# A change to a kernel

A Trainium2 kernel in Tile for eight cores. Each change is traced through the code before it is run; then its result is given, and at the end why.

## The inputs

From the reference program:

~~~python
D_MODEL = 1024
BATCH = 1
SEQ = 1024
DEPTH = 1
DSA_HEADS = D_MODEL // 128
DSA_HEAD_DIM = 64
DSA_LATENT = D_MODEL // 8
IDX_HEADS = 4
IDX_DIM = 32
TOPK_MAX = 256
DIFF_HEADS = D_MODEL // 256
DIFF_QK_DIM = 64
DIFF_V_DIM = 2 * DIFF_QK_DIM
DSA_OUT = DSA_HEADS * DSA_HEAD_DIM
DIFF_OUT = DIFF_HEADS * DIFF_V_DIM
MIX_WIDTH = DSA_OUT + DIFF_OUT
IN_SPLITS = (DSA_HEADS * DSA_HEAD_DIM,
             DSA_LATENT,
             IDX_HEADS * IDX_DIM,
             IDX_DIM,
             IDX_HEADS,
             DIFF_HEADS * 2 * DIFF_QK_DIM,
             DIFF_HEADS * 2 * DIFF_QK_DIM,
             DIFF_HEADS * DIFF_V_DIM)
IN_WIDTH = sum(IN_SPLITS)
Q_BLOCK = 128
N_GROUPS = 4
EXPERTS_PER_GROUP = 8
N_EXPERTS = N_GROUPS * EXPERTS_PER_GROUP
EXPERT_TOPK = 2
D_EXPERT = D_MODEL // 4
EPS = 1e-6
kernel_name = "hybrid_dsa_diffattn_hmoe_block"
_drawn_inputs = setup_float32
def setup_float32(seed: int = 0) -> dict:
    key = jax.random.key(0)
    ks = jax.random.split(key, 26)
    f32 = jnp.float32
    D = D_MODEL
    def nrm(k, shape, std):
        return jax.random.normal(k, shape, f32) * std
    def gain(k, shape):
        return 1.0 + 0.05 * jax.random.normal(k, shape, f32)
    return {
        "x": nrm(ks[0], (BATCH, SEQ, D), 1.0),
        "c": nrm(ks[1], (BATCH, D), 1.0),
        "w_ada": nrm(ks[2], (DEPTH, D, 6 * D), 0.5 * D ** -0.5),
        "b_ada": nrm(ks[3], (DEPTH, 6 * D), 0.02),
        "g_attn": gain(ks[4], (DEPTH, D)),
        "w_in": nrm(ks[5], (DEPTH, D, IN_WIDTH), D ** -0.5),
        "g_kv": gain(ks[6], (DEPTH, DSA_LATENT)),
        "w_uk": nrm(ks[7], (DEPTH, DSA_HEADS, DSA_LATENT, DSA_HEAD_DIM), DSA_LATENT ** -0.5),
        "w_uv": nrm(ks[8], (DEPTH, DSA_HEADS, DSA_LATENT, DSA_HEAD_DIM), DSA_LATENT ** -0.5),
        "lam_q1": nrm(ks[9], (DEPTH, DIFF_QK_DIM), 0.1),
        "lam_k1": nrm(ks[10], (DEPTH, DIFF_QK_DIM), 0.1),
        "lam_q2": nrm(ks[11], (DEPTH, DIFF_QK_DIM), 0.1),
        "lam_k2": nrm(ks[12], (DEPTH, DIFF_QK_DIM), 0.1),
        "g_sub": gain(ks[13], (DEPTH, DIFF_V_DIM)),
        "w_out": nrm(ks[14], (DEPTH, MIX_WIDTH, D), MIX_WIDTH ** -0.5),
        "g_moe": gain(ks[15], (DEPTH, D)),
        "w_group": nrm(ks[16], (DEPTH, D, N_GROUPS), D ** -0.5),
        "b_group": nrm(ks[17], (DEPTH, N_GROUPS), 0.01),
        "w_router": nrm(ks[18], (DEPTH, D, N_EXPERTS), D ** -0.5),
        "b_router": nrm(ks[19], (DEPTH, N_EXPERTS), 0.01),
        "w_gate": nrm(ks[20], (DEPTH, N_EXPERTS, D, D_EXPERT), D ** -0.5),
        "w_up": nrm(ks[21], (DEPTH, N_EXPERTS, D, D_EXPERT), D ** -0.5),
        "w_down": nrm(ks[22], (DEPTH, N_EXPERTS, D_EXPERT, D), D_EXPERT ** -0.5),
        "g_final": gain(ks[23], (D,)),
    }
def setup_float32(seed=0):
    import zlib
    import numpy as np
    out = dict(_drawn_inputs(seed))
    spreads = {}
    factors = {'g_kv': 7.386,
     'lam_q1': 8.0,
     'lam_k1': 8.0,
     'lam_k2': 43.744,
     'g_sub': 5.134,
     'g_moe': 3.457,
     'b_group': 8.0,
     'b_router': 8.0,
     'lam_q2': 8.0}
    for name, (base, spread) in spreads.items():
        noise = np.random.default_rng([zlib.crc32(name.encode()), seed]).standard_normal(out[name].shape)
        drawn = base * np.exp(spread * noise) if base else spread * noise
        out[name] = __import__('jax').numpy.asarray(drawn.astype(out[name].dtype))
    for name, factor in factors.items():
        out[name] = (out[name] * factor).astype(out[name].dtype)
    return out
def setup_inputs():
    return {k: jnp.asarray(v).astype(jnp.bfloat16) for k, v in setup_float32(0).items()}
~~~

## The kernel

This version passes the check below. Parts that the changes do not touch are left out, as marked.

~~~python
import ml_dtypes
import numpy as np
import concourse.bass as bass
import concourse.tile as tile
from concourse import mybir
from concourse.kernels.custom_comms.mesh import (
    tile_mesh_allgather_device,
    tile_mesh_alltoall_device,
)
F32 = mybir.dt.float32
BF = mybir.dt.bfloat16
F16 = mybir.dt.float16
I32 = mybir.dt.int32
ALU = mybir.AluOpType
AF = mybir.ActivationFunctionType
AX = mybir.AxisListType
GROUPS = [list(range(8))]
EPS = 1e-6
NB = 14
NC_ = 9
# ... lines 21 to 29 left out
def kernel(tc, ins, outs):
    nc = tc.nc
    V, S, T, G = nc.vector, nc.scalar, nc.tensor, nc.gpsimd
    out = outs[0]
    pid = nc.sync.partition_id()
    c_qtok = nc.inline_tensor(
        (8 * np.arange(128)[None, :] + np.arange(8)[:, None]).astype(np.float32), name="cst_qtok"
    )
    kt = np.broadcast_to(np.arange(1024, dtype=np.float16)[None, :], (128, 1024))
    c_kt = nc.inline_tensor(np.ascontiguousarray(kt), name="cst_ktok")
    al = np.zeros((40, 5120), np.float32)
    al[0, 0:1024] = 8 * (np.arange(1024) // 8)
    al[1, 0:1024] = np.arange(1024) % 8
    al[32:40, 0:1024] = 1.0
    for i in range(8):
        al[0:2, 1024 + 128 * i : 1152 + 128 * i] = 8.0 * 2.0 ** -(2 * (i % 4) + i // 4 + 1)
# ... lines 46 to 52 stand in the diff
    cc[:, 512] = np.arange(128)
    cc[:, 513:521] = 128 * np.arange(8)[None, :] + np.arange(128)[:, None] + 1
# ... lines 55 to 60 stand in the diff
    psA = tc.tile_pool(name="psA", bufs=2, space=bass.MemoryType.PSUM)
    psB = tc.tile_pool(name="psB", bufs=4, space=bass.MemoryType.PSUM)
    dr = tc.tile_pool(name="dr", bufs=1, space=bass.MemoryType.DRAM)
    with moe_w as mw, const as cp, psA as pa, psB as pb, dr as dp:
        def big():
            return pa.tile([128, 1024], F32, name="big")
        def one(dt=F32, n=512):
            return pb.tile([128, n], dt, name="one")
        with tc.tile_pool(name="att", bufs=1) as ap_, tc.tile_pool(name="wk", bufs=2) as wk:
# ... lines 70 to 72 left out
            pj = prj_cm.__enter__()
            ct = cp.tile([128, 1], BF, name="ct")
            nc.sync.dma_start(ct[:], ins["c"][:, :].rearrange("o p -> p o"))
            x = cp.tile([128, 1024], BF, name="x")
# ... lines 77 to 83 stand in the diff
            vecs = cp.tile([66, 128], BF, name="vecs")
            nc.scalar.dma_start(vecs[0:48, :], ins["b_ada"][0].rearrange("(j p) -> j p", p=128))
            nc.scalar.dma_start(vecs[48:56, :], ins["g_attn"][0].rearrange("(j p) -> j p", p=128))
            nc.scalar.dma_start(vecs[56:64, :], ins["g_moe"][0].rearrange("(j p) -> j p", p=128))
            nc.scalar.dma_start(vecs[64:65, :], ins["g_kv"][:, :])
            nc.scalar.dma_start(vecs[65:66, :], ins["g_sub"][:, :])
            ktok = ap_.tile([128, 1024], F16, name="ktok")
            wg = mw.tile([128, 4, 8, 512], BF, name="wg")
            wd = mw.tile([128, 4, 2, 1024], BF, name="wd")
            wa = wg[:, 0:2].rearrange("p a b c -> p (a b c)")[:, 0:6144]
# ... lines 94 to 100 left out
            alk = ap_.tile([128, 4096], BF, name="alk")
# ... lines 102 to 105 left out
            onesb = cp.tile([128, 128], BF, name="onesb")
# ... lines 107 to 111 left out
            identb = cp.tile([128, 128], BF, name="identb")
# ... lines 113 to 115 left out
            trib = cp.tile([128, 128], BF, name="trib")
# ... lines 117 to 148 left out
            pv = pb.tile([128, 66], BF, name="one")
# ... lines 150 to 152 left out
            mod0 = wk.tile([128, 48], F32, name="mod0")
            V.tensor_reduce(mod0[:], modg[:].rearrange("p r j -> p j r"), AX.X, ALU.add)
            mod = cp.tile([128, 48], F32, name="mod")
            V.tensor_tensor(mod[:], mod0[:], vT[:, 0:48], ALU.add)
            A1 = cp.tile([128, 8], F32, name="A1")
            V.scalar_tensor_tensor(A1[:], mod[:, 8:16], 1.0, vT[:, 48:56], ALU.add, ALU.mult)
            A2 = cp.tile([128, 8], F32, name="A2")
            V.scalar_tensor_tensor(A2[:], mod[:, 32:40], 1.0, vT[:, 56:64], ALU.add, ALU.mult)
            gs08 = cp.tile([128, 1], F32, name="gs08")
            V.tensor_scalar(gs08[:], vT[:, 65:66], 0.8, None, ALU.mult)
# ... lines 163 to 187 stand in the diff
                n = 0
                for k in range(8):
                    for t in range(2):
                        T.matmul(dst, cols(k), h16[:, t, k, :], start=(n == 0), stop=(n == 15))
                        n += 1
            def split(hi, lo, src):
                S.copy(hi, src)
                V.tensor_tensor(lo, src, hi, ALU.subtract)
            wik4 = pj.tile([128, 8, 4, 32], BF, name="wik4")
            V.tensor_copy(wik4[:], w_in[:, :, 768:800].unsqueeze(2).to_broadcast([128, 8, 4, 32]))
# ... lines 198 to 205 left out
            w_uv = ap_.tile([128, 8, 64], BF, name="w_uv")
            nc.sync.dma_start(w_uv[:], ins["w_uv"][0].rearrange("h c d -> c h d"))
            lamv = ap_.tile([128, 4, 64], BF, name="lamv")
            for i, n in enumerate(("lam_q1", "lam_k1", "lam_q2", "lam_k2")):
                nc.sync.dma_start(lamv[:, i, :], ins[n][0].partition_broadcast(128))
            gfin = cp.tile([128, 1024], BF, name="gfin")
            nc.sync.dma_start(gfin[:], ins["g_final"][:].partition_broadcast(128))
            rb = cp.tile([128, 36], BF, name="rb")
            nc.sync.dma_start(rb[:, 0:4], ins["b_group"][0].partition_broadcast(128))
            nc.sync.dma_start(rb[:, 4:36], ins["b_router"][0].partition_broadcast(128))
# ... lines 216 to 225 stand in the diff
            S.copy(sb1[:, 0:128], p[:, 0:128])
            for g in (32, 96):
                V.tensor_tensor(sb1[g : g + 32, 0:128], p[g : g + 32, 0:128], sb1[g : g + 32, 0:128], ALU.subtract)
            p = one()
            projT(p[:, 0:128], lambda k: w_in[:, k, 512:640])
            sq = wk.tile([128, 128], F32, name="sq")
            S.square(sq[:], p[:, 0:128])
            p2 = one()
            T.matmul(p2[:, 0:128], ones32[:], sq[:], start=True, stop=True)
            rl = wk.tile([128, 128], F32, name="rl")
# ... lines 236 to 241 left out
            K1 = kg.tile([128, 8, 384], F16, name="K1")
            tile_mesh_allgather_device(tc, K1[:], sb1[:], "R p f -> S p R f", replica_groups=GROUPS)
            iqS = ap_.tile([128, 4, 128], F16, name="iqS")
# ... lines 245 to 252 left out
            for k in range(8):
                for t in range(2):
                    T.matmul(p[:, 0:4], h16[:, t, k, :], w_in[:, k, 800:804], start=(n == 0), stop=(n == 15))
                    n += 1
            V.tensor_scalar(iw[:], p[:, 0:4], 0.5 * 32.0**-0.5, None, ALU.mult)
            sb2 = kg.tile([128, 8, 128], F16, name="sb2")
            for f in range(8):
                p = one()
                projT(p[:, 0:128], lambda k: w_in[:, k, 1316 + 128 * f : 1444 + 128 * f])
                S.copy(sb2[:, f, :], p[:, 0:128])
            K2 = kg.tile([128, 8, 1024], F16, name="K2")
# ... lines 264 to 277 stand in the diff
                if h == 0:
                    V.tensor_scalar(sc[:], rel[:].rearrange("p a b -> p (a b)"), iw[:, 0:1], None, ALU.mult)
                else:
                    V.scalar_tensor_tensor(sc[:], rel[:].rearrange("p a b -> p (a b)"), iw[:, h : h + 1], sc[:], ALU.mult, ALU.add)
            dbg(tc, "sc", sc[:])
            dq16 = ap_.tile([128, 2, 4, 128], F16, name="dq16")
            fq16 = ap_.tile([128, 4, 128], F16, name="fq16")
            for f in range(4):
                p = one()
# ... lines 287 to 293 left out
            pu = pb.tile([128, 512], BF, name="one")
# ... lines 295 to 301 left out
            for h in range(8):
                b0 = 64 * (h % 2)
                for t in range(2):
                    T.matmul(
                        pq[:, 512 * (h % 2) + 128 * (h // 2) : 512 * (h % 2) + 128 * (h // 2) + 128],
                        ukT[b0 : b0 + 64, h // 2, :],
                        dq16[b0 : b0 + 64, t, h // 2, :],
                        start=(t == 0),
                        stop=(t == 1),
                    )
            split(qa[:, 0].rearrange("p a b -> p (a b)"), qa[:, 1].rearrange("p a b -> p (a b)"), pq[:])
# ... lines 313 to 318 stand in the diff
            V.tensor_tensor(lamt[:], lamv[:, 0:4:2, :], lamv[:, 1:4:2, :], ALU.mult)
            lams = wk.tile([128, 2], F32, name="lams")
            V.tensor_reduce(lams[:], lamt[:], AX.X, ALU.add)
            lame = wk.tile([128, 2], F32, name="lame")
            S.activation(lame[:], lams[:], AF.Exp)
            nlam = cp.tile([128, 1], F32, name="nlam")
            V.tensor_tensor(nlam[:], lame[:, 1:2], lame[:, 0:1], ALU.subtract)
            V.tensor_scalar(nlam[:], nlam[:], -(0.8 - 0.6), None, ALU.add)
            yb = dp.tile([1024, 1024], BF, name="yb")
# ... lines 328 to 333 stand in the diff
                    nc.sync.dma_start(dst, src[:, e, bass.ds(pid, 1), :, :].rearrange("p o k c -> p (o k) c"))
            cbb = a2.tile([128, 1024], BF, name="cbb")
            V.tensor_scalar(cbb[:], ktok[:], qtok[:], NEG, ALU.is_gt, ALU.mult)
            c16 = a2.tile([128, 1024], F16, name="c16")
            V.tensor_scalar(c16[:], ktok[:], qtok[:], -30000.0, ALU.is_gt, ALU.mult)
            kz = a2.tile([128, 1024], F16, name="kz")
            V.tensor_scalar(kz[:], ktok[:], -1.0 / 2048, None, ALU.mult)
            D = wk.tile([128, 1], F32, name="D")
            V.tensor_reduce(D[:], sc[:], AX.X, ALU.max, apply_absolute_value=True)
            V.tensor_scalar(D[:], D[:], 1e-20, None, ALU.max)
            rD = wk.tile([128, 1], F32, name="rD")
# ... lines 345 to 377 stand in the diff
            V.tensor_scalar(jj[:], cnt[:], -1.0, 255.0, ALU.mult, ALU.add)
            oh = wk.tile([128, 8], F32, name="oh")
            V.tensor_scalar(oh[:], cst[:, 521:529], jj[:], None, ALU.is_equal)
            V.tensor_tensor(oh[:], oh[:], t8[:], ALU.mult)
            thr = wk.tile([128, 1], F32, name="thr")
# ... lines 383 to 389 stand in the diff
            wr = cp.tile([128, 8, 36], F32, name="wr")
            G.tensor_copy(wr[:], wrb[:])
            oT = ap_.tile([128, 2, 8, 128], F16, name="oT")
            Vn = a2.tile([128, 2, 8, 128], F16, name="Vn")
            Fv = a2.tile([128, 8, 4, 128], F16, name="Fv")
            def chunk(t, lo_, kc):
                return t[:, :, lo_ + 16 * kc : lo_ + 16 * kc + 16].rearrange("c r p -> c p r")
            KN = a2.tile([128, 2, 1024], F16, name="KN")
            FN = a2.tile([128, 4, 1024], F16, name="FN")
# ... lines 399 to 409 left out
                pz = pb.tile([128, 8, 128], F16, name="one")
# ... lines 411 to 413 left out
            for h in range(4):
                fvn = wk.tile([128, 1024], F16, name="fvn")
                S.copy(
# ... lines 417 to 419 left out
                pz = pb.tile([128, 8, 128], F16, name="one")
                for kc in range(8):
                    T.transpose(pz[:, kc, :], fvn[:, 128 * kc : 128 * kc + 128], ident16[:])
                V.tensor_copy(Fv[:, :, h, :], pz[:])
            kg_cm.__exit__(None, None, None)
            wo_cm = tc.tile_pool(name="wo", bufs=1, side="right")
# ... lines 426 to 431 stand in the diff
                M = wk.tile([128, 8], F32, name="M")
                for i in range(8):
                    p = big()
                    m0 = 64 * (i // 4)
                    for f in range(2):
                        o = p[:, 512 * f : 512 * (f + 1)]
                        A0 = 1024 + 1024 * kind + 128 * i
                        T.matmul(o, alk[:, A0 : A0 + 128], alk[:, 512 * f : 512 * (f + 1)], start=True, stop=False)
                        if dsa:
                            T.matmul(o, qa[:, 0, i, :], KN[:, 0, 512 * f : 512 * f + 512], start=False, stop=True)
# ... lines 442 to 454 left out
                pz = pb.tile([40, 128], BF, name="one")
                T.transpose(pz[:], Mn[:], identb[:])
                R0 = 1024 + 1024 * kind
                R = alk[:, R0 : R0 + 1024].rearrange("p (h q) -> p h q", h=8)
# ... lines 459 to 464 left out
                oln = a2.tile([128, 8, 128], F32, name="oln")
                o2 = [one(), one()]
                d2 = [one(), one()]
                for kc in range(8):
# ... lines 469 to 472 left out
                    for g in range(2):
# ... lines 474 to 480 left out
                        else:
                            for i in range(4 * g, 4 * g + 4):
                                m0 = 64 * (i // 4)
                                T.matmul(
# ... lines 485 to 489 left out
                                    skip_group_check=True,
                                )
                            T.matmul(
# ... lines 493 to 497 left out
                                skip_group_check=True,
# ... lines 499 to 501 left out
                    S.activation(
# ... lines 503 to 505 left out
                        scale=0.125,
                    )
                    for g in range(2):
# ... lines 509 to 516 left out
                        else:
                            for h in range(4):
                                T.matmul(
# ... lines 520 to 524 left out
                                    skip_group_check=True,
# ... lines 526 to 537 left out
                if dsa:
                    ol = a2.tile([128, 2, 1024], F16, name="hT")
                    split(ol[:, 0], ol[:, 1], oln[:].rearrange("p a b -> p (a b)"))
                    po = one()
                    for h in range(8):
                        b0 = 64 * (h % 2)
                        for t in range(2):
                            T.matmul(
# ... lines 546 to 550 left out
                                skip_group_check=True,
# ... lines 552 to 555 left out
                else:
                    ov = oln[:].rearrange("e (m h) q -> e m h q", h=4, m=2)
                    av = wo.tile([128, 4, 128], F32, name="av")
                    V.scalar_tensor_tensor(av[:], ov[:, 1], nlam[:], ov[:, 0], ALU.mult, ALU.add)
                    sqd = wo.tile([128, 512], F32, name="sqd")
                    S.square(sqd[:], av[:].rearrange("p a b -> p (a b)"))
                    ps = one()
                    T.matmul(ps[:], ones32[:], sqd[:], start=True, stop=True)
                    rs = wo.tile([128, 512], F32, name="rs")
# ... lines 565 to 571 stand in the diff
                    split(
                        oT[:, 0, 4:8].rearrange("p a b -> p (a b)"), oT[:, 1, 4:8].rearrange("p a b -> p (a b)"), on[:]
                    )
# ... lines 575 to 580 stand in the diff
                for k in (4, 5, 6, 7, 0, 1, 2, 3):
                    for t in range(2):
                        T.matmul(
# ... lines 584 to 589 left out
            for f in range(2):
                fs = slice(512 * f, 512 * f + 512)
                V.tensor_tensor(x2[:, fs], po[:, fs], ga[:, fs], ALU.mult)
                V.tensor_tensor(x2[:, fs], x2[:, fs], x[:, fs], ALU.add)
            dbg(tc, "x2", x2[:])
            r2 = rstd_of(x2[:], "b")
            xn2 = a2.tile([128, 1024], F32, name="xn")
            V.tensor_scalar(xn2[:], x2[:], r2[:], None, ALU.mult)
# ... lines 598 to 617 stand in the diff
            gmx = wk.tile([128, 4], F32, name="gmx")
            V.tensor_reduce(gmx[:, 0:1], lg[:, 0:4], AX.X, ALU.max)
            V.tensor_scalar(gmx[:, 1:2], gmx[:, 0:1], -1.0, None, ALU.mult)
            ge4 = wk.tile([128, 4], F32, name="ge4")
            S.activation(ge4[:], lg[:, 0:4], AF.Exp, bias=gmx[:, 1:2])
            V.tensor_reduce(gmx[:, 2:3], ge4[:], AX.X, ALU.add)
            V.reciprocal(gmx[:, 3:4], gmx[:, 2:3])
            gn = wk.tile([128, 4], F32, name="gn")
            V.tensor_scalar(gn[:], lg[:, 0:4], gmx[:, 0:1], NEG, ALU.is_lt, ALU.mult)
            em = wk.tile([128, 4, 8], F32, name="em")
# ... lines 628 to 636 left out
            dv = wk.tile([128, 4], F32, name="dv")
            V.tensor_tensor(dv[:, 0:1], e8[:, 1:2], e8[:, 0:1], ALU.subtract)
            S.activation(dv[:, 1:2], dv[:, 0:1], AF.Exp)
            V.tensor_scalar(dv[:, 2:3], dv[:, 1:2], 1.0, None, ALU.add)
            V.reciprocal(dv[:, 3:4], dv[:, 2:3])
            w12 = cp.tile([128, 2], F32, name="w12")
            V.tensor_tensor(w12[:, 0:1], dv[:, 3:4], gmx[:, 3:4], ALU.mult)
            V.tensor_tensor(w12[:, 1:2], w12[:, 0:1], dv[:, 1:2], ALU.mult)
            i8 = wk.tile([128, 8], mybir.dt.uint32, name="i8")
            V.max_index(i8[:], e8[:], emf)
# ... lines 647 to 656 stand in the diff
            V.tensor_scalar(s7[:], i8[:, 0:2], 7, None, ALU.bitwise_and)
            yix = cp.tile([128, 2], I32, name="yix")
# ... lines 659 to 709 stand in the diff
                    for r in range(8):
                        T.matmul(
                            pi[:, e : e + 1],
                            PM[:, r, 128 * e : 128 * e + 128],
                            tokid[:, r : r + 1],
# ... lines 715 to 728 stand in the diff
                for e in range(nb):
                    xe = mk.tile([128, 1024], BF, name="xe%d" % e)
                    G.indirect_dma_start(
                        out=xe[:],
                        out_offset=None,
                        in_=h2d[:],
                        in_offset=bass.IndirectOffsetOnAxis(ap=ti[:, e : e + 1], axis=0),
# ... lines 736 to 751 stand in the diff
                    for dst, c in ((pg, f), (pu_, 2 + f)):
                        for k in range(8):
                            T.matmul(dst[:, 0:n], gw(k, c), xT[:, k, :], start=(k == 0), stop=(k == 7))
                    sg_ = mk.tile([128, n], F32, name="sg_")
                    S.activation(sg_[:], pg[:, 0:n], AF.Silu)
                    V.tensor_tensor(hid[:, f], sg_[:], pu_[:, 0:n], ALU.mult)
                for b in range(nb):
                    py = big()
                    for f in range(2):
                        for k in range(2):
                            T.matmul(
                                py[:, 512 * f : 512 * f + 512],
                                hid[:, k, 128 * b : 128 * b + 128],
                                dw(k, f),
                                start=(k == 0),
                                stop=(k == 1),
                            )
                    ye = mk.tile([128, 1024], BF, name="ye")
                    V.tensor_copy(ye[:, 0:512], py[:, 0:512])
                    S.copy(ye[:, 512:1024], py[:, 512:1024])
                    G.indirect_dma_start(
                        out=yb[:],
                        out_offset=bass.IndirectOffsetOnAxis(ap=to[:, c0 + b : c0 + b + 1], axis=0),
                        in_=ye[:],
                        in_offset=None,
# ... lines 777 to 833 stand in the diff
            )
            yy = mo.tile([128, 2, 1024], BF, name="yy")
            for t in range(2):
                G.indirect_dma_start(
# ... lines 838 to 840 left out
                    in_offset=bass.IndirectOffsetOnAxis(ap=yix[:, t : t + 1], axis=0),
                )
            ys = mo.tile([128, 1024], F32, name="ys")
# ... lines 844 to 858 left out
~~~

## The check

Each version is built for the chip and then run in the instruction-level simulator with its race detector on. The run must end, and the outputs must be finite and agree with the reference within bounds. A version can fail by a data race, a semaphore race, a deadlock, NaN or inf, wrong values, a read of memory that it has not written, or a refusal by the build. The simulator fills memory that was never written with NaN and refuses most reads of bytes that still belong to an earlier tile. Tile gives a tile its slot at its first write; tiles of one tag take their slots in the order in which the code first writes them, while other ready work may be reordered; a deadlock over slots is found when the kernel is built. The race detector takes semaphore waits and drains, with what follows from them, as order. Queue order serves between TensorE's matmuls and transposes, except in the row-tile case below; on another engine it does not order a compute instruction's write after an earlier compute instruction's read, whatever the distance. It also counts as data races, when nothing orders them, two engines on one PSUM bank and 32-partition quadrant, reads included; two matmuls from different row tiles of one tiling mode into one bank and quadrant; and two Pool instructions in which different Q7 cores both read or both write the same 16 partitions, the cores being counted from each operand's start partition. A wait on an engine's compute instruction covers its earlier compute instructions. Most reads of SBUF or PSUM bytes last written under another tensor's name are refused, padding included.

## Change 1, to the kernel above

~~~diff
--- before.py
+++ after.py
@@ -46,7 +46,7 @@
         al[0:2, 2048 + 128 * i : 2176 + 128 * i] = 8.0 * 2.0 ** (-2.0 * (i % 4 + 1))
         al[32 + i, 3072 + 128 * i : 3200 + 128 * i] = 1.0
     c_al = nc.inline_tensor(al[:, 0:4096].astype(ml_dtypes.bfloat16), name="cst_alibi")
-    cc = np.zeros((128, 660), np.float32)
+    cc = np.zeros((128, 980), np.float32)
     cc[:, 0:128] = np.eye(128)
     cc[:, 128:256] = np.triu(np.ones((128, 128)), 1)
     cc[:, 256:512] = np.arange(256)[None, :]
@@ -55,6 +55,12 @@
     cc[:, 521:529] = np.arange(8)[None, :]
     cc[:, 529:545] = np.repeat(128.0 + 256 * np.arange(4), 4)[None, :]
     cc[:, 545:549] = 128 * np.arange(4)[None, :]
+    cc[:, 549:581] = (8 * np.arange(4)[None, :] + np.arange(8)[:, None]).reshape(1, 32)
+    lm = np.zeros((5, 4, 4))
+    for e in range(5):
+        lm[e, :, 0:e] = 1
+    cc[:, 581:661] = lm.reshape(1, 80)
+    cc[:, 661:917] = np.arange(512, 768)[None, :]
     c_cc = nc.inline_tensor(cc, name="cst_all")
     moe_w = tc.tile_pool(name="moew", bufs=1)
     const = tc.tile_pool(name="const", bufs=1)
@@ -77,7 +83,7 @@
             nc.sync.dma_start(
                 x[:], ins["x"][0].rearrange("(p r) d -> p r d", r=8)[:, bass.ds(pid, 1), :].rearrange("p o d -> p (o d)")
             )
-            cst = cp.tile([128, 660], F32, name="cst")
+            cst = cp.tile([128, 980], F32, name="cst")
             nc.scalar.dma_start(cst[:], c_cc[:, :])
             ident = cst[:, 0:128]
             iot = cst[:, 256:512]
@@ -163,25 +169,24 @@
             for i, (a, b) in enumerate(((1316, 1828), (1828, 2340), (0, 512), (804, 1316))):
                 V.tensor_copy(w_in[:, 0, a : a + 1], mod[:, i : i + 1])
                 nc.sync.dma_start(w_in[:, :, a:b], wsrc[:, :, a:b])
-            gd = dp.tile([24, 128], F32, name="gd")
+            gd = dp.tile([32, 128], F32, name="gd")
+            gsrc = cp.tile([128, 32], F32, name="gsrc")
             ga = cp.tile([128, 1024], F32, name="ga")
             gm = cp.tile([128, 1024], F32, name="gm")
             hT = pj.tile([128, 8, 128], F32, name="hT")
             h16 = pj.tile([128, 2, 8, 128], F16, name="h16")
             def modulate(dst, src, A, b0):
-                for j in (0, 4, 1, 5, 2, 6, 3, 7):
-                    pj_ = src[:, 128 * j : 128 * (j + 1)]
-                    if j < 4:
-                        V.tensor_scalar(
-                            dst[:, j, :], pj_, A[:, j : j + 1], mod[:, b0 + j : b0 + j + 1], ALU.mult, ALU.add
-                        )
-                    else:
-                        S.activation(
-                            dst[:, j, :], pj_, AF.Identity, bias=mod[:, b0 + j : b0 + j + 1], scale=A[:, j : j + 1]
-                        )
+                for j in range(8):
+                    S.activation(
+                        dst[:, j, :],
+                        src[:, 128 * j : 128 * (j + 1)],
+                        AF.Identity,
+                        bias=mod[:, b0 + j : b0 + j + 1],
+                        scale=A[:, j : j + 1],
+                    )
             modulate(hT, pt, A1, 0)
-            for j in (4, 0):
-                S.copy(h16[:, 0, j : j + 4], hT[:, j : j + 4])
+            for j in (0, 4):
+                V.tensor_copy(h16[:, 0, j : j + 4], hT[:, j : j + 4])
                 V.tensor_tensor(h16[:, 1, j : j + 4], hT[:, j : j + 4], h16[:, 0, j : j + 4], ALU.subtract)
             dbg(tc, "hT", hT[:])
             def projT(dst, cols):
@@ -216,10 +221,6 @@
             wrb = cp.tile([128, 8, 36], BF, name="wrb")
             nc.sync.dma_start(wrb[:, :, 0:4], ins["w_group"][0].rearrange("(k p) c -> p k c", p=128))
             nc.sync.dma_start(wrb[:, :, 4:36], ins["w_router"][0].rearrange("(k p) c -> p k c", p=128))
-            nc.sync.dma_start(gd[0:8, :].rearrange("j p -> p j"), mod[:, 16:24])
-            nc.sync.dma_start(gd[8:16, :].rearrange("j p -> p j"), mod[:, 40:48])
-            nc.sync.dma_start(ga[:], gd[0:8, :].rearrange("j p -> (j p)").partition_broadcast(128))
-            nc.sync.dma_start(gm[:], gd[8:16, :].rearrange("j p -> (j p)").partition_broadcast(128))
             sb1 = kg.tile([128, 384], F16, name="sb1")
             p = one()
             projT(p[:, 0:128], lambda k: wik4[:, k].rearrange("p a b -> p (a b)"))
@@ -264,14 +265,13 @@
             tile_mesh_allgather_device(
                 tc, K2[:], sb2[:].rearrange("p a b -> p (a b)"), "R p f -> S p R f", replica_groups=GROUPS
             )
-            IN = ap_.tile([128, 1024], F16, name="IN")
-            V.tensor_copy(IN[:].rearrange("c (p r) -> c p r", r=8), K1[:, :, 0:128].rearrange("c r p -> c p r"))
+            KI = K1[:, :, 0:128].rearrange("c r p -> c p r")
             sc = ap_.tile([128, 1024], F32, name="sc")
             for h in range(4):
                 p = big()
                 for f in range(2):
                     T.matmul(
-                        p[:, 512 * f : 512 * (f + 1)], iqS[:, h, :], IN[:, 512 * f : 512 * (f + 1)], start=True, stop=True
+                        p[:, 512 * f : 512 * (f + 1)], iqS[:, h, :], KI[:, 64 * f : 64 * (f + 1), :], start=True, stop=True
                     )
                 rel = pj.tile([128, 8, 128], F32, name=("xn", "hT")[h % 2])
                 S.activation(rel[:].rearrange("p a b -> p (a b)"), p[:], AF.Relu)
@@ -313,6 +313,9 @@
             prj_cm.__exit__(None, None, None)
             at2_cm = tc.tile_pool(name="at2", bufs=1)
             a2 = at2_cm.__enter__()
+            nc.sync.dma_start(gd[:].rearrange("j p -> p j"), gsrc[:])
+            nc.sync.dma_start(ga[:], gd[0:8, :].rearrange("j p -> (j p)").partition_broadcast(128))
+            nc.sync.dma_start(gm[:], gd[8:16, :].rearrange("j p -> (j p)").partition_broadcast(128))
             zt_ = a2.tile([128, 2048], BF, name="oln")
             V.memset(zt_[:, 0:1024], 0.0)
             lamt = wk.tile([128, 2, 64], F32, name="lamt")
@@ -328,6 +331,10 @@
             for r in range(8):
                 nc.sync.dma_start(yb[128 * r : 128 * r + 128, :], zt_[:, 0:1024])
             G.tensor_copy(wg[:, 0, 0, 0:1], K2[:, 0, 0:1])
+            G.tensor_copy(gsrc[:, 0:8], mod[:, 16:24])
+            G.tensor_copy(gsrc[:, 8:16], mod[:, 40:48])
+            G.tensor_copy(gsrc[:, 16:24], A2[:])
+            G.tensor_copy(gsrc[:, 24:32], mod[:, 24:32])
             for e in range(4):
                 for dst, n in ((wg[:, e, :, 0:256], "w_gate"), (wg[:, e, :, 256:512], "w_up"), (wd[:, e], "w_down")):
                     src = ins[n][0].rearrange("(g s) (k p) c -> p g s k c", s=8, p=128)
@@ -345,33 +352,35 @@
             V.reciprocal(rD[:], D[:])
             sg = ap_.tile([128, 1024], F16, name="IN")
             S.sign(sg[:], sc[:])
+            V.tensor_scalar(c16[:], c16[:], 3.0, None, ALU.add)
             sgc = a2.tile([128, 1024], F16, name="sgc")
             G.tensor_tensor(sgc[:], sg[:], c16[:], ALU.add)
             zt = a2.tile([128, 1024], F32, name="zt")
             V.scalar_tensor_tensor(zt[:], sc[:], 0.0, kz[:], ALU.is_equal, ALU.mult)
             V.tensor_tensor(zt[:], zt[:], sgc[:], ALU.add)
             V.scalar_tensor_tensor(sc[:], sc[:], rD[:], zt[:], ALU.mult, ALU.add)
-            s16 = a2.tile([128, 1024], F16, name="c16")
-            S.copy(s16[:], sc[:])
-            th = wk.tile([128, 1], F32, name="th")
-            V.memset(th[:], 0.0)
+            nth = wk.tile([128, 1], F32, name="nth")
+            G.memset(nth[:], -3.0)
             cnt = wk.tile([128, 1], F32, name="cnt")
+            acc = wk.tile([128, 1], F32, name="acc")
             gg = wk.tile([128, 1], F32, name="gg")
+            nb_ = wk.tile([128, 1], F32, name="nb_")
             cj = a2.tile([128, 1024], F16, name="cj")
             st = 2.01
             for i in range(NB):
-                st = st / 2 + (2.0**-11 if i == NC_ else 0.0)
-                V.tensor_scalar(cj[:], (s16 if i < NC_ else sc)[:], th[:], 0.0, ALU.is_ge, ALU.add, accum_out=cnt[:])
-                V.tensor_scalar(gg[:], cnt[:], 255.5, 2 * st, ALU.is_ge, ALU.mult)
-                V.scalar_tensor_tensor(th[:], gg[:], -st, th[:], ALU.add, ALU.add)
+                st = st / 2
+                S.activation(cj[:], sc[:], AF.Sign, bias=nth[:], accum_out=acc[:])
+                G.tensor_scalar(nb_[:], nth[:], st, None, ALU.add)
+                G.tensor_scalar(gg[:], acc[:], -513.0, 2 * st, ALU.is_ge, ALU.mult)
+                G.tensor_tensor(nth[:], nb_[:], gg[:], ALU.subtract)
             hi = wk.tile([128, 1], F32, name="hi")
             lo = wk.tile([128, 1], F32, name="lo")
-            V.tensor_scalar(hi[:], th[:], st, None, ALU.add)
-            V.tensor_scalar(lo[:], th[:], -st, None, ALU.add)
-            V.tensor_scalar(cj[:], sc[:], hi[:], 0.0, ALU.is_ge, ALU.add, accum_out=cnt[:])
+            V.tensor_scalar(hi[:], nth[:], -1.0, st, ALU.mult, ALU.add)
+            V.tensor_scalar(lo[:], nth[:], -1.0, -st, ALU.mult, ALU.add)
             wn = a2.tile([128, 1024], F32, name="zt")
-            V.tensor_scalar(wn[:], sc[:], hi[:], -1e31, ALU.is_ge, ALU.mult)
-            V.tensor_tensor(wn[:], wn[:], sc[:], ALU.add)
+            V.scalar_tensor_tensor(wn[:], sc[:], hi[:], sc[:], ALU.is_lt, ALU.mult)
+            cj2 = a2.tile([128, 1024], F16, name="c16")
+            V.tensor_scalar(cj2[:], sc[:], hi[:], 0.0, ALU.is_ge, ALU.add, accum_out=cnt[:])
             t8 = wk.tile([128, 8], F32, name="t8")
             V.max(t8[:], wn[:])
             jj = wk.tile([128, 1], F32, name="jj")
@@ -383,7 +392,7 @@
             V.tensor_reduce(thr[:], oh[:], AX.X, ALU.add)
             V.tensor_scalar(jj[:], jj[:], 7.5, lo[:], ALU.is_gt, ALU.mult)
             V.tensor_tensor(thr[:], thr[:], jj[:], ALU.add)
-            V.memset(thr[0:32, :], -3.0)
+            V.memset(thr[0:32, :], 0.0)
             mneg = a2.tile([128, 1024], BF, name="sgc")
             V.tensor_scalar(mneg[:], sc[:], thr[:], NEG, ALU.is_lt, ALU.mult)
             dbg(tc, "mneg", mneg[:])
@@ -426,6 +435,10 @@
             wo = wo_cm.__enter__()
             w_out = wo.tile([128, 8, 1024], BF, name="w_out")
             nc.sync.dma_start(w_out[:], ins["w_out"][0].rearrange("(k p) c -> p k c", p=128))
+            A2r = wo.tile([128, 1024], F32, name="A2r")
+            nc.sync.dma_start(A2r[:], gd[16:24, :].rearrange("j p -> (j p)").partition_broadcast(128))
+            s2r = ap_.tile([128, 1024], F32, name="sc")
+            nc.sync.dma_start(s2r[:], gd[24:32, :].rearrange("j p -> (j p)").partition_broadcast(128))
             def attention(kind):
                 dsa = kind == 0
                 mask = mneg if dsa else cbb
@@ -565,7 +578,7 @@
                     V.tensor_scalar(rs[:], ps[:], 1.0 / 128, EPS, ALU.mult, ALU.add)
                     S.sqrt(rs[:], rs[:])
                     V.reciprocal(rs[:], rs[:])
-                    on = wo.tile([128, 512], F32, name="on")
+                    on = wo.tile([128, 512], F32, name="sqd")
                     V.scalar_tensor_tensor(
                         on[:], av[:].rearrange("p a b -> p (a b)"), gs08[:], rs[:], ALU.mult, ALU.mult
                     )
@@ -575,6 +588,8 @@
             attention(1)
             attention(0)
             dbg(tc, "oT", oT[:].rearrange("p a b c -> p (a b c)"))
+            dm = wk.tile([128, 1], F32, name="dm")
+            S.sqrt(dm[:], alk[:, 0:1])
             po = big()
             x2 = cp.tile([128, 1024], F32, name="x2")
             for f in range(2):
@@ -598,20 +613,17 @@
             pt = big()
             for j in range(8):
                 T.transpose(pt[:, 128 * j : 128 * (j + 1)], xn2[:, 128 * j : 128 * (j + 1)], ident)
+            h2f = a2.tile([128, 1024], F32, name="oln")
+            V.scalar_tensor_tensor(h2f[:], x2[:], r2[:], A2r[:], ALU.mult, ALU.mult)
+            h2b = wo.tile([128, 1024], BF, name="h2b")
+            V.tensor_tensor(h2b[:], h2f[:], s2r[:], ALU.add)
+            h2d = dp.tile([1024, 1024], BF, name="h2d")
+            tile_mesh_allgather_device(tc, h2d[:], h2b[:], "R p d -> S (R p) d", replica_groups=GROUPS)
             h2T = a2.tile([128, 8, 128], F32, name="hT")
             modulate(h2T, pt, A2, 24)
-            h2Tb = a2.tile([128, 8, 128], BF, name="h2Tb")
-            S.copy(h2Tb[:], h2T[:])
             pl = one()
             for k in range(8):
                 T.matmul(pl[:, 0:36], h2T[:, k, :], wr[:, k, :], start=(k == 0), stop=(k == 7))
-            ph = pb.tile([128, 1024], BF, name="one")
-            for k in range(8):
-                T.transpose(ph[:, 128 * k : 128 * k + 128], h2Tb[:, k, :], identb[:])
-            h2b = cp.tile([128, 1024], BF, name="h2b")
-            V.tensor_copy(h2b[:], ph[:])
-            h2d = dp.tile([1024, 1024], BF, name="h2d")
-            tile_mesh_allgather_device(tc, h2d[:], h2b[:], "R p d -> S (R p) d", replica_groups=GROUPS)
             lg = wk.tile([128, 36], F32, name="lg")
             V.tensor_tensor(lg[:], pl[:, 0:36], rb[:], ALU.add)
             dbg(tc, "lg", lg[:])
@@ -647,10 +659,9 @@
             i8f = wk.tile([128, 2], F32, name="i8f")
             V.tensor_copy(i8f[:], i8[:, 0:2])
             gt = wk.tile([128, 32], F32, name="gt")
-            V.tensor_scalar(gt[:], iot[:, 0:32], i8f[:, 0:1], None, ALU.is_equal)
-            V.scalar_tensor_tensor(gt[:], iot[:, 0:32], i8f[:, 1:2], gt[:], ALU.is_equal, ALU.add)
-            gts = wk.tile([128, 8, 4], F32, name="gts")
-            V.tensor_copy(gts[:], gt[:].rearrange("p (g s) -> p s g", s=8))
+            V.tensor_scalar(gt[:], cst[:, 549:581], i8f[:, 0:1], None, ALU.is_equal)
+            V.scalar_tensor_tensor(gt[:], cst[:, 549:581], i8f[:, 1:2], gt[:], ALU.is_equal, ALU.add)
+            gts = gt[:].rearrange("p (s g) -> p s g", s=8)
             dbg(tc, "gt", gt[:])
             ge = cp.tile([128, 8, 4], F32, name="ge")
             s7 = wk.tile([128, 2], mybir.dt.uint32, name="s7")
@@ -659,51 +670,85 @@
             V.tensor_scalar(yix[:], s7[:], 128.0, cst[:, 512:513], ALU.mult, ALU.add)
             wo_cm.__exit__(None, None, None)
             at2_cm.__exit__(None, None, None)
-            tile_mesh_alltoall_device(tc, ge[:], gts[:], replica_groups=GROUPS)
+            tile_mesh_alltoall_device(tc, ge[:], gts, replica_groups=GROUPS)
         with tc.tile_pool(name="moe", bufs=1) as mo, tc.tile_pool(name="mk", bufs=2) as mk:
             gef = ge[:].rearrange("p r e -> p (r e)")
-            mb = mo.tile([128, 32], BF, name="mb")
-            V.tensor_copy(mb[:], gef)
-            pp = one()
-            T.matmul(pp[:, 0:32], trib[:], mb[:], start=True, stop=True)
-            T.matmul(pp[:, 32:64], onesb[:], mb[:], start=True, stop=True)
+            mb = mo.tile([128, 8, 4], BF, name="mb")
+            V.tensor_copy(mb[:], ge[:])
             tokid = mo.tile([128, 8], F16, name="tokid")
             V.tensor_copy(tokid[:], cst[:, 513:521])
+            io16 = mo.tile([128, 768], F16, name="io16")
+            V.tensor_copy(io16[:, 0:256], iot)
+            V.tensor_scalar(io16[:, 256:512], iot, 256.0, None, ALU.add)
+            V.tensor_copy(io16[:, 512:768], cst[:, 661:917])
+            pp = one()
+            rank = pp[:, 0:36].rearrange("p (r e) -> p r e", e=4)
+            T.matmul(pp[:, 0:32], trib[:], mb[:].rearrange("p r e -> p (r e)"), start=True, stop=True)
+            T.matmul(rank[:, 8, :], onesb[:], mb[:, 7, :], start=True, stop=True)
+            pp2 = one()
+            off = pp2[:, 0:36].rearrange("p (r e) -> p r e", e=4)
+            for r in range(8):
+                T.matmul(
+                    off[:, r + 1 :, :],
+                    onesb[:],
+                    mb[:, r : r + 1, :].to_broadcast([128, 8 - r, 4]),
+                    start=(r == 0),
+                    stop=True,
+                    skip_group_check=True,
+                )
             tot = mo.tile([128, 9, 4], F32, name="tot")
             V.memset(tot[:, 0, :], 0.0)
-            for r in range(8):
-                V.tensor_tensor(tot[:, r + 1, :], tot[:, r, :], pp[:, 32 + 4 * r : 36 + 4 * r], ALU.add)
-            rank = mo.tile([128, 32], F32, name="rank")
-            V.tensor_tensor(rank[:], pp[:, 0:32], tot[:, 0:8, :].rearrange("p r e -> p (r e)"), ALU.add)
-            def slots(name, off):
-                s4 = mo.tile([128, 8, 4], F32, name=name + "4")
-                V.tensor_tensor(
-                    s4[:],
-                    rank[:].rearrange("p (r e) -> p r e", e=4),
-                    off.unsqueeze(1).to_broadcast([128, 8, 4]),
-                    ALU.add,
-                )
-                V.tensor_tensor(s4[:], s4[:], ge[:], ALU.mult)
-                s1 = mo.tile([128, 8], F32, name=name)
-                V.tensor_reduce(s1[:], s4[:], AX.X, ALU.add)
-                return s1
-            lt = mo.tile([128, 32], F32, name="lt")
-            V.scalar_tensor_tensor(lt[:], rank[:], 127.5, gef, ALU.is_lt, ALU.mult)
-            first = mo.tile([128, 8], F32, name="first")
-            V.tensor_reduce(first[:], lt[:].rearrange("p (r e) -> p r e", e=4), AX.X, ALU.add)
-            any_ = mo.tile([128, 8], F32, name="any_")
-            V.tensor_reduce(any_[:], ge[:], AX.X, ALU.add)
-            sl1 = slots("sl1", cst[:, 545:549])
+            V.tensor_copy(tot[:, 1:9, :], off[:, 1:9, :])
+            rk = mo.tile([128, 8, 4], F32, name="rk")
+            V.tensor_tensor(rk[:], rank[:, 0:8, :], tot[:, 0:8, :], ALU.add)
+            tl = mo.tile([128, 16], F32, name="tl")
+            V.tensor_tensor(
+                tl[:].rearrange("p (k e) -> p k e", e=4),
+                tot[:, 8:9, :].to_broadcast([128, 4, 4]),
+                cst[:, 529:545].rearrange("p (k e) -> p k e", e=4),
+                ALU.is_gt,
+            )
+            tc5 = mo.tile([128, 5, 16], F32, name="tc5")
+            V.tensor_tensor(
+                tc5[:],
+                tl[:].unsqueeze(1).to_broadcast([128, 5, 16]),
+                cst[:, 581:661].rearrange("p (a b) -> p a b", b=16),
+                ALU.mult,
+            )
+            cum = mo.tile([128, 5], F32, name="cum")
+            V.tensor_reduce(cum[:], tc5[:], AX.X, ALU.add)
+            lt = mo.tile([128, 8, 4], F32, name="lt")
+            V.scalar_tensor_tensor(lt[:], rk[:], 127.5, ge[:], ALU.is_lt, ALU.mult)
+            ov = mo.tile([128, 4], F32, name="ov")
+            V.tensor_scalar(ov[:], cum[:, 0:4], 256.0, 384.0, ALU.mult, ALU.add)
+            dl_ = mo.tile([128, 4], F32, name="dl_")
+            V.tensor_tensor(dl_[:], cst[:, 545:549], ov[:], ALU.subtract)
+            def eb(t):
+                return t[:].unsqueeze(1).to_broadcast([128, 8, 4])
+            V.tensor_tensor(rk[:], rk[:], eb(ov), ALU.add)
+            V.tensor_tensor(rk[:], rk[:], ge[:], ALU.mult)
+            V.tensor_tensor(lt[:], lt[:], eb(dl_), ALU.mult)
+            V.tensor_tensor(rk[:], rk[:], lt[:], ALU.add)
             nf = mo.tile([128, 8], F32, name="nf")
-            V.tensor_scalar(nf[:], first[:], -30000.0, 30000.0, ALU.mult, ALU.add)
-            V.tensor_tensor(sl1[:], sl1[:], nf[:], ALU.add)
-            io16 = mo.tile([128, 512], F16, name="io16")
-            V.tensor_copy(io16[:, 0:256], iot)
-            V.tensor_scalar(io16[:, 256:512], iot, 256.0, None, ALU.add)
-            def perm(slot, w):
-                PM = mk.tile([128, 8, w], F16, name="PM")
+            V.tensor_reduce(nf[:], ge[:], AX.X, ALU.add)
+            V.tensor_scalar(nf[:], nf[:], -30000.0, 30000.0, ALU.mult, ALU.add)
+            slot = mo.tile([128, 8], F32, name="slot")
+            V.tensor_reduce(slot[:], rk[:], AX.X, ALU.add)
+            V.tensor_tensor(slot[:], slot[:], nf[:], ALU.add)
+            nit = mo.tile([128, 1], I32, name="nit")
+            V.tensor_scalar(nit[:], cum[:, 4:5], 1.0, None, ALU.max)
+            def expert_of_extra():
+                le = mk.tile([128, 4], F32, name="le")
+                V.tensor_scalar(le[:], cum[:, 1:5], 0.5, None, ALU.is_lt)
+                ee = mk.tile([128, 1], F32, name="ee")
+                V.tensor_reduce(ee[:], le[:], AX.X, ALU.add)
+                ei = mk.tile([128, 1], I32, name="ei")
+                V.tensor_scalar(ei[:], ee[:], 3.0, None, ALU.min)
+                return nc.values_load(ei[0:1, 0:1], engines=[mybir.EngineType.PE], min_val=0, max_val=3)
+            def perm(lo_, w):
+                PM = mk.tile([128, 8, w], F16, name="PM%d" % w)
                 for r in range(8):
-                    V.tensor_scalar(PM[:, r, :], io16[:, 0:w], slot[:, r : r + 1], None, ALU.is_equal)
+                    V.tensor_scalar(PM[:, r, :], io16[:, lo_ : lo_ + w], slot[:, r : r + 1], None, ALU.is_equal)
                 nb = w // 128
                 pi = one()
                 for e in range(nb):
@@ -715,14 +760,12 @@
                             start=(r == 0),
                             stop=(r == 7),
                         )
+                ti = mk.tile([128, nb], I32, name="ti%d" % w)
+                V.tensor_scalar(ti[:], pi[:, 0:nb], -1.0, 0.0, ALU.add, ALU.max)
                 tk = mk.tile([128, nb], F32, name="tk")
-                V.tensor_scalar(tk[:], pi[:, 0:nb], -1.0, 0.0, ALU.add, ALU.max)
-                ti = mk.tile([128, nb], I32, name="ti")
-                V.tensor_copy(ti[:], tk[:])
                 V.tensor_scalar(tk[:], pi[:, 0:nb], 0.0, 5000.0, ALU.is_equal, ALU.mult)
-                V.tensor_tensor(tk[:], tk[:], pi[:, 0:nb], ALU.add)
-                to = mk.tile([128, nb], I32, name="to")
-                V.tensor_scalar(to[:], tk[:], -1.0, None, ALU.add)
+                to = mk.tile([128, nb], I32, name="to%d" % w)
+                V.scalar_tensor_tensor(to[:], pi[:, 0:nb], -1.0, tk[:], ALU.add, ALU.add)
                 return ti, to
             def gather(ti, nb):
                 xs = []
@@ -736,16 +779,18 @@
                     )
                     xs.append(xe)
                 return xs
-            def ffn(xs, to, c0, gw, dw):
+            def turn(xs, name):
                 nb = len(xs)
-                n = 128 * nb
-                xT = mk.tile([128, 8, n], BF, name="xT")
+                xT = mk.tile([128, 8, 128 * nb], BF, name=name)
                 for b in range(nb):
-                    px = pb.tile([128, 8, 128], BF, name="one")
+                    px = pa.tile([128, 2, 8, 128], BF, name="big")
                     for k in range(8):
-                        T.transpose(px[:, k, :], xs[b][:, 128 * k : 128 * k + 128], identb[:])
-                    V.tensor_copy(xT[:, 0:4, 128 * b : 128 * b + 128], px[:, 0:4])
-                    S.copy(xT[:, 4:8, 128 * b : 128 * b + 128], px[:, 4:8])
+                        T.transpose(px[:, 0, k, :], xs[b][:, 128 * k : 128 * k + 128], identb[:])
+                    (V.tensor_copy if b % 2 == 0 else S.copy)(xT[:, :, 128 * b : 128 * b + 128], px[:, 0])
+                return xT
+            def ffn(xT, to, c0, gw, dw):
+                n = xT.shape[2]
+                nb = n // 128
                 hid = mk.tile([128, 2, n], BF, name="hid")
                 for f in range(2):
                     pg, pu_ = one(), one()
@@ -777,57 +822,31 @@
                         bounds_check=1023,
                         oob_is_err=False,
                     )
-            ti, to = perm(sl1, 512)
-            xs = gather(ti, 4)
-            tl = mo.tile([128, 4, 4], F32, name="tl")
-            V.tensor_tensor(
-                tl[:],
-                tot[:, 8, :].unsqueeze(1).to_broadcast([128, 4, 4]),
-                cst[:, 529:545].rearrange("p (k e) -> p k e", e=4),
-                ALU.is_gt,
-            )
-            cum = mo.tile([128, 5], F32, name="cum")
-            V.memset(cum[:, 0:1], 0.0)
-            nt = mo.tile([128, 4], F32, name="nt")
-            V.tensor_reduce(nt[:], tl[:].rearrange("p k e -> p e k"), AX.X, ALU.add)
-            for e in range(4):
-                V.tensor_tensor(cum[:, e + 1 : e + 2], cum[:, e : e + 1], nt[:, e : e + 1], ALU.add)
-            nit = mo.tile([128, 1], I32, name="nit")
-            V.tensor_copy(nit[:], cum[:, 4:5])
-            cb = mo.tile([128, 4], F32, name="cb")
-            V.tensor_scalar(cb[:], cum[:, 0:4], 256.0, -128.0, ALU.mult, ALU.add)
-            sl2 = slots("sl2", cb[:])
-            V.tensor_tensor(nf[:], any_[:], first[:], ALU.subtract)
-            V.tensor_scalar(nf[:], nf[:], -30000.0, 30000.0, ALU.mult, ALU.add)
-            V.tensor_tensor(sl2[:], sl2[:], nf[:], ALU.add)
+            def extra_w(ev):
+                return (
+                    lambda k, c: wg[:, bass.ds(ev, 1), k, 128 * c : 128 * c + 128].rearrange("p o c -> p (o c)"),
+                    lambda k, f: wd[:, bass.ds(ev, 1), k, 512 * f : 512 * f + 512].rearrange("p o c -> p (o c)"),
+                )
+            ti, to = perm(0, 768)
+            xs = gather(ti, 6)
+            xTs = [turn([xs[e]], "xT%d" % e) for e in range(4)]
             for e in range(4):
                 ffn(
-                    [xs[e]],
+                    xTs[e],
                     to,
                     e,
                     lambda k, c: wg[:, e, k, 128 * c : 128 * c + 128],
                     lambda k, f: wd[:, e, k, 512 * f : 512 * f + 512],
                 )
-            n_it = nc.values_load(nit[0:1, 0:1], min_val=0, max_val=8)
-            with tc.For_i(0, n_it) as _i:
-                ee = mk.tile([128, 2], F32, name="ee")
-                le = mk.tile([128, 4], F32, name="le")
-                V.tensor_scalar(le[:], cum[:, 1:5], 0.5, None, ALU.is_lt)
-                V.tensor_reduce(ee[:, 0:1], le[:], AX.X, ALU.add)
-                ei = mk.tile([128, 1], I32, name="ei")
-                V.tensor_copy(ei[:], ee[:, 0:1])
-                ev = nc.values_load(ei[0:1, 0:1], engines=[mybir.EngineType.PE], min_val=0, max_val=3)
-                ti2, to2 = perm(sl2, 256)
-                xs2 = gather(ti2, 2)
-                V.tensor_scalar(sl2[:], sl2[:], -256.0, None, ALU.add)
+            ev = expert_of_extra()
+            ffn(turn(xs[4:6], "xTx"), to, 4, *extra_w(ev))
+            n_it = nc.values_load(nit[0:1, 0:1], min_val=1, max_val=8)
+            with tc.For_i(1, n_it) as _i:
+                V.tensor_scalar(slot[:], slot[:], -256.0, None, ALU.add)
                 V.tensor_scalar(cum[:], cum[:], -1.0, None, ALU.add)
-                ffn(
-                    xs2,
-                    to2,
-                    0,
-                    lambda k, c: wg[:, bass.ds(ev, 1), k, 128 * c : 128 * c + 128].rearrange("p o c -> p (o c)"),
-                    lambda k, f: wd[:, bass.ds(ev, 1), k, 512 * f : 512 * f + 512].rearrange("p o c -> p (o c)"),
-                )
+                ev2 = expert_of_extra()
+                ti2, to2 = perm(512, 256)
+                ffn(turn(gather(ti2, 2), "xTx"), to2, 0, *extra_w(ev2))
             yr = dp.tile([1024, 1024], BF, name="yr")
             tile_mesh_alltoall_device(
                 tc, yr[:].flatten(), yb[:].flatten(), "R (S c) -> S (R c)", replica_groups=GROUPS
~~~

### Trace

1. Hunks in order.
 - `cc`/`cst` widen from 660 to 980 columns. New tables sit at 549:581, 581:661 and 661:917.
 - `gd` grows to [32,128]. A new cp tile `gsrc` [128,32] F32 appears. `modulate` goes wholly to ScalarE, and the h16 copies go to VectorE.
 - The four DMAs through `gd` into `ga`/`gm` leave the projection phase.
 - `IN` is replaced by the view `KI` of `K1`.
 - After at2 opens: `gsrc` to `gd`, `gd` to `ga`, `gd` to `gm`.
 - After the yb zeroing: four Pool copies into `gsrc`.
 - Top-k: scores are shifted by 3, and the bisection moves to ScalarE Sign and Pool. `cj2` uses tag c16, and the row fill becomes 0.0.
 - `A2r` (wo) and `s2r` (tag sc) are loaded from gd rows 16:32. `on` takes tag sqd. A dummy sqrt is added.
 - `h2b` is built token-major, without transposes.
 - `gt` is laid out as (s g).
 - MoE: one 768-slot permutation, ranks by matmul, xT tiles turned through tag big, and a loop starting at 1.

2. Constants. 549:581 holds 8g+s with s outer: `8*arange(4)[None] + arange(8)[:,None]` has shape (8,4), giving 32 values. `lm` is 5*16 = 80 values, filling 581:661. 661:917 is 256 values, 512 to 767. All fit in 980.

3. `modulate` on ScalarE reads `pt`, a PSUM tile, with [P,1] scale and bias. This is legal, since ScalarE reads PSUM and takes pointer operands. The h16 order changes only which half is first, and each half is copied before its subtract. No fault arises here.

4. `KI[:, 64*f:64*(f+1), :]` is [128,64,8] = 512 moving columns over a strided view of K1. Partition dim 0 is untouched, so the operand is legal. Column order (p r) equals the old IN order. K1 must outlive this read; it belongs to kg, which exits only after the V/F transposes.

5. Does every byte of `gsrc` have a writer before its first read? The tile is created by `gsrc = cp.tile([128, 32], F32, name="gsrc")`. In code order the next line naming it is `nc.sync.dma_start(gd[:].rearrange("j p -> p j"), gsrc[:])`, directly after `a2 = at2_cm.__enter__()`. The writers, `G.tensor_copy(gsrc[:, 0:8], mod[:, 16:24])`, then 8:16, 16:24 and 24:32, stand in the next hunk, after the loop `for r in range(8): nc.sync.dma_start(yb[...])` and after `G.tensor_copy(wg[:, 0, 0, 0:1], K2[:, 0, 0:1])`.

6. Could left-out lines write it earlier? The left-out lines are untouched by the change, and `gsrc` is a name the change introduces, so no unchanged line can hold it. Neither of these hunks is inside a function called later; both are straight-line code at the same level. The read therefore comes first in program order.

7. Could the scheduler repair the order? Dependencies are recorded as instructions are traced. The DMA is traced with no earlier writer, so it gets no read-after-write edge. The later Pool copies are traced as writes after that read, so they are held behind the DMA. Reordering of ready work cannot turn this into read after write. All 128 x 32 floats that the DMA reads are thus unwritten under the name gsrc: NaN, or bytes of whatever held the place. This holds on every schedule.

8. What follows if the read were let through? `gd` would hold NaN, and `ga[:]` would take gd rows 0:8. `V.tensor_tensor(x2[:, fs], po[:, fs], ga[:, fs], ALU.mult)` would make x2 NaN. `A2r` and `s2r` would be hit the same way. That comes after the illegal read itself. A tile takes its slot at its first write, so the read also meets a tile with no slot yet. Whether the builder objects there is not shown; the fact itself is a read of unwritten memory.

9. Top-k arithmetic. `c16` becomes 3 for allowed keys; for barred ones -29997 rounds in fp16 to -30000, where the spacing is 16. Allowed scores lie in [1,5], with zeros at 3 - k/2048. First trip: st = 1.005, threshold 3. Middle trip 7: st = 2.01/128 = 0.0157. Last trip: st = 2.01/16384 = 1.23e-4. Is -513 the right cut? With 256 keys above and 768 below, acc = -512; with 255 and 769 it is -514; with 255, one equal and 768, it is -513. The cut equals count >= 256. `nb_ - gg` raises the threshold by st when the count is met and lowers it by st otherwise, as before. `wn = (sc < hi)*sc` leaves 0 for keys at or above hi, below every allowed score, so the top eight are right. The fill 0.0 passes every allowed score and bars -30000.

10. Slot reuse. `cj2` follows c16, whose last reader is the Pool add. `s2r` follows sc, whose last printed readers are `mneg` and dbg. `on` follows sqd, whose reader is the matmul feeding ps, and `on` needs rs made from ps. `h2f` follows the second oln. Each successor is first written after its predecessor's readers in code order.

11. Space. cp changes by +1280 +128 -2048, wo by +4096 +2048 -2048, a2 by -2048. A total cannot be formed with attention's tiles left out.

12. MoE ranks. `off[:, r+1:, :]` is written for r = 0..7. For r = 0, start clears the bank's bits and columns 1..8 are written; for r = 7 only column 8 accumulates. Column 0 is never written, and the copy takes `off[:, 1:9, :]` while `tot[:, 0]` is memset. `rank[:, 8, :]`, started in the same bank after `rank` 0:8, clears only bits, and nothing adds onto the first columns later.

13. Slots. First tiles have rk < 127.5: rk + ov + 128e - ov = rk + 128e. Overflow with rank 128 and cum 0 gives 128 + 384 = 512, the start of the extra window. Each loop trip lowers slot by 256 and cum by 1, so first-tile slots fall at most to 255 and below, outside 512:768. `nit` is at least 1, so `For_i(1, 1)` runs no trip and `For_i(1, 3)` runs two. fp16 slot ids up to 767 are exact. This closes by the numbers.

14. Weighing. The one certain fault is the DMA of `gsrc` ahead of its only four writers, on every schedule and long before any output. NaN in x2 would be its consequence, and a refusal at build for a tile read without a slot is the nearest alternative. The forecast is failure by a read of memory never written.

Verdict before the run: it reads memory that it has not written, or goes out of bounds (chance of passing: 3 in 100).

### Result

The version read memory that it had not written, or went out of bounds.

~~~text
concourse.bass_interp.WorkerFailure: Worker process crashed during simulation: 1 (exit code 1), 2 (exit code 1), 3 (exit code 1), 4 (exit code 1), 6 (exit code 1), 7 (exit code 1)
Worker 1 raised RuntimeError: Attempt to read data for sbuf tensor gsrc_271 (id: 38) accessed memory that's uninitialized
(The other workers' errors are in this exception's `raised`, and on stderr.)
~~~

## Trying a fix

Steps 5 to 7 found this fault. The message's sbuf tensor gsrc_271 is `gsrc`, reported by Worker 1, and its uninitialized read is the DMA into `gd`. Moving the three DMAs below the four Pool copies supplies the writers and keeps the copies behind the `K2` copy.

~~~diff
--- before.py
+++ after.py
@@ -314,7 +314,4 @@
             at2_cm = tc.tile_pool(name="at2", bufs=1)
             a2 = at2_cm.__enter__()
-            nc.sync.dma_start(gd[:].rearrange("j p -> p j"), gsrc[:])
-            nc.sync.dma_start(ga[:], gd[0:8, :].rearrange("j p -> (j p)").partition_broadcast(128))
-            nc.sync.dma_start(gm[:], gd[8:16, :].rearrange("j p -> (j p)").partition_broadcast(128))
             zt_ = a2.tile([128, 2048], BF, name="oln")
             V.memset(zt_[:, 0:1024], 0.0)
@@ -336,4 +333,7 @@
             G.tensor_copy(gsrc[:, 16:24], A2[:])
             G.tensor_copy(gsrc[:, 24:32], mod[:, 24:32])
+            nc.sync.dma_start(gd[:].rearrange("j p -> p j"), gsrc[:])
+            nc.sync.dma_start(ga[:], gd[0:8, :].rearrange("j p -> (j p)").partition_broadcast(128))
+            nc.sync.dma_start(gm[:], gd[8:16, :].rearrange("j p -> (j p)").partition_broadcast(128))
             for e in range(4):
                 for dst, n in ((wg[:, e, :, 0:256], "w_gate"), (wg[:, e, :, 256:512], "w_up"), (wd[:, e], "w_down")):
~~~

The four copies fill columns 0:32 on all partitions before the DMA is traced, so it waits for them; the reads of `gd` for `ga`, `gm`, `A2r` and `s2r` follow its write. No tile or byte is added. The copies all start at partition 0, so Pool cores stay aligned. What remains is a fault hidden behind the first, most likely in the reused tags, the shifted top-k or the 768-slot permutation. Chance of passing: 77 in 100.

The patched version passed the check.

The pass confirms that the moved DMAs and the rest of the change meet the check together; no hunk was tested alone, and the patched version was not run on a chip. The patch cures the fault and gives up only the early place of the three DMAs. "keeps the copies behind the `K2` copy" is true of code order only: they share no data with it. Moving the copies above the DMAs instead should also do, by the same ordering (not run).

## Why change 1 failed

The deciding rule, that unwritten memory may as a rule not be read, is the check's. Before the change the DMAs into `gd` read `mod` itself, which `V.tensor_tensor` had written above them.

A chip would be harmed too (not run): the DMA would carry leftover bytes into `gd`, then into `ga`, `gm`, `A2r` and `s2r`, giving a wrong `x2` and wrong values after it.

The trace in hindsight. The trace's forecast was right, by the true cause. Step 5 decided it; step 6 ruled out left-out writers because the name is new, and step 7 ruled out reordering.

Two side claims are false. Step 10 says of `sc` "whose last printed readers are `mneg` and dbg": the last printed reader is the `mneg` compare alone, since `dbg(tc, "sc", sc[:])` comes before the scores are shifted and `dbg(tc, "mneg", mneg[:])` reads `mneg`. The slot conclusion stands. Step 9 says "The cut equals count >= 256", which holds only while at most one key equals the threshold: with 254 keys above, two equal and 768 below, the count is 256 but `acc` is -514 and misses the cut. This played no part in the failure.

The result settles step 8's doubt: the build accepted the tile, and the simulator refused the read. Step 11 left its space total open because attention's tiles are left out; the patched version passes, so space sufficed.

To carry over. When a change adds a staging tile and moves the DMA that reads it, list the writers of that tile and check that every byte a read takes has a writer before that read in code order; the dependency tracking orders accesses as traced and does not fetch a later write forward.
